# A change to a kernel

A Trainium2 kernel in raw Bass. Each change is traced through the code before it is run; then its result is given, and at the end why.

## The inputs

From the reference program:

~~~python
D_MODEL = 1024
BATCH = 1
SEQ = 256
DEPTH = 2
N_EVEN = (DEPTH + 1) // 2
N_ODD = DEPTH // 2
EPS = 1e-6
LRU_WIDTH = D_MODEL // 2
LRU_BLOCKS = 8
LRU_BLOCK = LRU_WIDTH // LRU_BLOCKS
CONV_W = 4
LRU_C = 8.0
FOX_HEADS = 8
FOX_HEAD_DIM = (D_MODEL // 2) // FOX_HEADS
FOX_WIDTH = FOX_HEADS * FOX_HEAD_DIM
Q_BLOCK = 128
EVEN_SPLITS = [LRU_WIDTH, 2 * LRU_WIDTH, 2 * LRU_WIDTH + FOX_WIDTH, 2 * LRU_WIDTH + 2 * FOX_WIDTH, 2 * LRU_WIDTH + 3 * FOX_WIDTH]
EVEN_IN = 2 * LRU_WIDTH + 3 * FOX_WIDTH + FOX_HEADS
GLA_HEADS = 4
GLA_DK = (D_MODEL // 2) // GLA_HEADS
GLA_DV = D_MODEL // GLA_HEADS
GLA_RANK = 16
GLA_TAU = 16.0
GLA_CHUNK = 64
GLA_KW = GLA_HEADS * GLA_DK
GLA_VW = GLA_HEADS * GLA_DV
ODD_SPLITS = [GLA_KW, 2 * GLA_KW, 2 * GLA_KW + GLA_VW, 2 * GLA_KW + 2 * GLA_VW]
ODD_IN = 2 * GLA_KW + 2 * GLA_VW + GLA_RANK
D_FF = 2816
N_EXPERTS = 8
TOP_K = 2
D_FF_EXPERT = 3584
N_MIXERS = 4
GROUP_W = D_MODEL // N_MIXERS
HEAD_DIM = 64
FFN_RESID = 0.5
SC_WIDTH = 3
def setup_inputs(seed=0):
    out = dict(first_inputs(seed))
    for name, value in second_inputs(seed + 1).items():
        if name != "x":
            out[name + "_2"] = value
    return out
def setup_inputs(seed=0):
    import zlib
    import numpy as np
    out = dict(_drawn_inputs(seed))
    spreads = {}
    factors = {'ev_ga_b': 8.0,
     'ev_gx_b': 8.0,
     'ev_f_b': 84.68,
     'od_gate_b': 8.159,
     'rk_k_a_2': 32.498,
     'od_head_norm': 2.757}
    for name, (base, spread) in spreads.items():
        noise = np.random.default_rng([zlib.crc32(name.encode()), seed]).standard_normal(out[name].shape)
        drawn = base * np.exp(spread * noise) if base else spread * noise
        out[name] = __import__('jax').numpy.asarray(drawn.astype(out[name].dtype))
    for name, factor in factors.items():
        out[name] = (out[name] * factor).astype(out[name].dtype)
    return out
~~~

## The kernel

This version passes the check below. Parts that the changes do not touch are left out, as marked.

~~~python
from contextlib import ExitStack
import concourse.bass as bass
from concourse import mybir
F32 = mybir.dt.float32
F32R = mybir.dt.float32r
ALU = mybir.AluOpType
ACT = mybir.ActivationFunctionType
AX = mybir.AxisListType
P = 128
S = 256
TT = S // P
D = 1024
KT = D // P
F_DENSE = 2816 // P
F_EXPERT = 3584 // P
NE = 8
RING = 6
LEAD = 3
EPS = 1e-6
LN_EPS = 1e-5
# ... lines 21 to 27 stand in the diff
def build(nc, A, out):
    ctx = ExitStack()
    with ctx:
        ctx.enter_context(nc.allow_non_contiguous_dma(reason="small parameter rows"))
        def sb(name, shape, dt=F32):
            return ctx.enter_context(nc.sbuf_tensor(name, shape, dt))
# ... lines 34 to 36 left out
        at = {"c": 0, "q": 0, "t": 0}
# ... lines 38 to 52 left out
        EV_FFN = phase("ffn", tiles=F_DENSE, experts=1, w1=A["ev_ffn_w1"], w3=A["ev_ffn_w3"], w2=A["ev_ffn_w2"])
        OD_PROJ = phase("proj", w=A["od_w_in"][0], cols=OD_COLS)
        OD_OUT = phase("out", w=A["od_w_out"][0])
        MOE = phase("ffn", tiles=NE * F_EXPERT, experts=NE, w1=A["od_exp_w1"][0], w3=A["od_exp_w3"][0],
                    w2=A["od_exp_w2"][0])
        HY = []
        for l in range(2):
            f1 = phase("ffn", tiles=F_DENSE, experts=1, w1=A["ffn1_w_gate_2"][l:l + 1],
                       w3=A["ffn1_w_up_2"][l:l + 1], w2=A["ffn1_w_down_2"][l:l + 1])
            pr = phase("proj", w=A["w_in_2"][l], cols=HY_COLS)
            ou = phase("out", w=A["w_out_2"][l])
            f2 = phase("ffn", tiles=F_DENSE, experts=1, w1=A["ffn2_w_gate_2"][l:l + 1],
                       w3=A["ffn2_w_up_2"][l:l + 1], w2=A["ffn2_w_down_2"][l:l + 1])
            HY.append((f1, pr, ou, f2))
        N_CHUNKS = at["c"]
        width = {}
        for ph in plan:
# ... lines 70 to 73 left out
        WHI = sb("whi_ring", [P, RING, 1024], F32R)
        WLO = sb("wlo_ring", [P, RING, 1024], F32R)
        XHI = sb("xhi", [P, KT, S], F32R)
        XLO = sb("xlo", [P, KT, S], F32R)
        H = sb("h", [P, TT, D])
        HID = sb("hid", [P, 2, S])
        HIDHI = sb("hidhi", [P, 2, S], F32R)
        HIDLO = sb("hidlo", [P, 2, S], F32R)
        SIL = sb("sil", [P, 2, S])
        IDENT = sb("ident", [P, P])
        ONES = sb("ones", [P, P])
        UPPER = sb("upper", [P, P])
        UPPER64 = sb("upper64", [P, P])
        STRICT64 = sb("strict64", [P, P])
        LEVEL = sb("level", [P, 6, P])
        BLOCK64 = sb("block64", [P, P])
# ... lines 90 to 96 stand in the diff
        STAT = sb("stat", [P, 84])
        ARENA = sb("arena", [P, ARENA_W])
        HN = ARENA[:, ARENA_W - 2 * D:].rearrange("p (t d) -> p t d", t=TT)
        class Carve:
            def __init__(self):
                self.at = 0
            def __call__(self, *dims, dt=F32, parts=P):
# ... lines 104 to 110 left out
                    ap = ap.rearrange("p (a b) -> p a b", a=dims[0])
                elif len(dims) == 3:
# ... lines 113 to 122 stand in the diff
        ksr_ready sct_mm sct_ready upd_ready state_ready o_ready o_ssq og_ready silug_ready
        up_in_ready lrk_ready up_mm upsig_ready pexp_in pexp_ready kk_in nrm_mm abkr_ready rows_tp rows_ready
# ... lines 125 to 128 left out
        raw_full = [sem(f"raw_full{i}") for i in range(RING)]
        gbc_full = [sem(f"gbc_full{i}") for i in range(2)]
# ... lines 131 to 185 left out
        PT = c(2, 2, P)
        AMX, ASUM, AREC = c(16), c(16), c(16)
# ... lines 188 to 193 stand in the diff
        GXX, GE, BC_, EB, ENB = c(4, S), c(4, S), c(4, S), c(4, S), c(4, S)
# ... lines 195 to 207 stand in the diff
        SGB = c(P, parts=4)
        SGG, SGBB = c(256), c(256)
        HY_EARLY = c.at
# ... lines 211 to 227 left out
        c.at = HY_EARLY
# ... lines 229 to 231 left out
        c.at = HY_DEC
        XT, LM, T1 = c(2, 512), c(2, 512), c(512)
        block = ctx.enter_context(nc.Block())
        def order(eng, name):
            n = [0]
            def link(ins):
                n[0] += 1
                ins.then_inc(s[name], 1)
                eng.wait_ge(s[name], n[0])
            return link
        def wait(eng, name, n):
            if not isinstance(n, int) or n > 0:
                eng.wait_ge(s[name], n)
        @block.sync
        def _(sp):
            def load(c_, slot, src):
                if not isinstance(c_, int) or c_ >= RING:
                    sp.wait_ge(s["lo_ready"], c_ - RING + 1)
                sp.dma_start(RAW[:, slot, :].rearrange("p (k n) -> p k n", k=src.shape[1]) if src.shape[1] * src.shape[2] == 1024
                             else RAW[:, slot, 0:src.shape[1] * src.shape[2]].rearrange("p (k n) -> p k n", k=src.shape[1]),
                             src).then_inc(raw_full[slot], 16)
            def columns(w, at_, n):
                return w[:, bass.ds(at_, n)].rearrange("(k p) n -> p k n", p=P)
            def rows(w, at_):
                return w[bass.ds(at_, P), :].rearrange("p (k n) -> p k n", k=1)
            for ph in plan:
# ... lines 258 to 266 left out
                else:
                    F = ph["tiles"] // ph["experts"]
                    w1, w3 = ph["w1"].rearrange("e k n -> e k n"), ph["w3"]
                    w2 = ph["w2"].rearrange("e f n -> (e f) n")
                    def w13(e, j, c_, slot):
                        for w in (w1, w3):
                            if isinstance(e, int):
                                src = columns(w[e], j * P, P)
                            else:
# ... lines 276 to 301 stand in the diff
        @block.gpsimd
        def _(pool):
            link = order(pool, "pool_order")
            pool.dma_start(H[:, :, :], A["x"][0].rearrange("(t p) d -> p t d", p=P)).then_inc(s["x_loaded"], 16)
            link(nc.gpsimd.memset(ROWS[:, :, :], 0.0))
            for dst, src in row_loads:
                pool.dma_start(dst, src).then_inc(s["loads_done"], 16)
            link(nc.gpsimd.memset(GA[:, :, :], 0.0))
            link(nc.gpsimd.memset(GX[:, :, :], 0.0))
            for dst, src in ((GA, A["ev_ga_w"]), (GX, A["ev_gx_w"])):
                for n in range(8):
                    o = 64 * (n % 2)
                    pool.dma_start(dst[o:o + 64, n // 2, o:o + 64], src[0, n]).then_inc(s["loads_done"], 16)
            pool.dma_start(FB[:, :], A["ev_f_b"].broadcast_to([P, 8])).then_inc(s["loads_done"], 16)
# ... lines 316 to 330 left out
            select(UPPER[:, :], ALU.is_ge, 0.0, [[1, P]], 0, -1)
            link(nc.gpsimd.tensor_tensor(UPPER64[:, :], UPPER[:, :], BLOCK64[:, :], ALU.mult))
# ... lines 333 to 340 stand in the diff
                view = LEVEL[:, lv, :].rearrange("p (b o x) -> p b o x", b=nb, o=2)
                link(nc.gpsimd.memset(view[:, :, 0, :], 0.0))
# ... lines 343 to 349 stand in the diff
                pool.dma_start(GBC[:, i % 2, :], g.rearrange("(a n) -> a n", a=1).broadcast_to([P, D]))\
                    .then_inc(gbc_full[i % 2], 16)
                if i == 0:
                    pool.wait_ge(s["mixer_done"], 1)
# ... lines 354 to 361 stand in the diff
                                     (SGW[:, :, :], A["sg_w_2"][l].rearrange("h t s -> t h s")),
                                     (SGB[:, :], A["sg_b_2"][l]),
# ... lines 364 to 392 left out
            def nxt(name, by=1):
                n[name] = n.get(name, 0) + by
                return n[name]
            return nxt
        def last_chunk(ph):
            return ph["c0"] + (KT if ph["kind"] == "out" else 3 * ph["tiles"]) - 1
# ... lines 399 to 401 left out
        def _(pe):
# ... lines 403 to 411 left out
            def x_wait(first, kt):
                if first:
                    pe.wait_ge(s["x_ready"], nxt("x_ready"))
            def project(ph, dest):
                for i, n in enumerate(ph["cols"]):
# ... lines 417 to 433 left out
                    last.then_inc(s["chunk_used"], 1)
            def output(ph):
                for kt in range(KT):
                    c_ = ph["c0"] + kt
                    wait(pe, "lo_ready", c_ + 1)
                    if kt == 0:
                        pe.wait_ge(s["x_ready"], nxt("x_ready", KT))
                    wh, wl = WHI[:, c_ % RING, :], WLO[:, c_ % RING, :]
                    for t in range(TT):
                        for a, (x, w) in enumerate(((XHI, wh), (XHI, wl), (XLO, wh))):
                            for h in range(2):
# ... lines 445 to 482 stand in the diff
                    for j in range(2):
                        for t in range(TT):
                            kt = 2 * b + j
# ... lines 486 to 530 left out
            def odd_mixer():
# ... lines 532 to 553 left out
                for n in range(4):
# ... lines 555 to 562 left out
                    for h in range(4):
                        if n:
                            last = mm(OB[t][h // 2][o:o + 64, (h % 2) * 256:(h % 2 + 1) * 256],
                                      EB[:, h, n * 64:(n + 1) * 64], ST[:, h, :], start=False, stop=True,
                                      skip_group_check=True)
# ... lines 568 to 575 left out
            def router():
                pe.wait_ge(s["x_ready"], KT * 6)
                for t in range(TT):
                    for kt in range(KT):
                        for a, x in enumerate((XHI, XLO)):
# ... lines 581 to 592 stand in the diff
                for h in R(4):
                    last = tr(BANK[2][:, h * P:(h + 1) * P], SGW[:, h, :], IDENT[:, :])
# ... lines 595 to 705 left out
            pe.wait_ge(s["loads_done"], 16 * N_LOADS)
            pe.wait_ge(s["rows_zero"], 1)
# ... lines 708 to 720 left out
            turn(OG, "og_ready")
# ... lines 722 to 728 stand in the diff
                ffn(f1)
                turn(HN, "hn_ready")
# ... lines 731 to 736 left out
        def _(act):
            nxt = counter()
            link = order(act, "act_order")
            af = nc.scalar.activation
            top = [0]
            def split_hi(c_, slot, n=1024):
                if isinstance(c_, int):
                    act.wait_ge(raw_full[slot], 16 * (c_ // RING + 1))
                    wait(act, "chunk_used", c_ - RING + 1)
                nc.scalar.copy(WHI[:, slot, 0:n], RAW[:, slot, 0:n]).then_inc(s["hi_ready"], 1)
            def ahead(c_):
                while top[0] < min(c_ + LEAD + 1, N_CHUNKS):
                    split_hi(top[0], top[0] % RING, words(top[0]))
                    top[0] += 1
            def norm():
                for t in range(TT):
                    act.wait_ge(s["h_ready"], nxt("h_ready"))
                    af(HN[:, t, :], H[:, t, :], ACT.Square, scale=D ** -0.5, accum_out=STAT[:, t:t + 1])\
                        .then_inc(s["ssq_ready"], 1)
            def gain(name):
                for b in range(4):
                    act.wait_ge(s["tp_ready"], nxt("tp_ready"))
                    for j in range(2):
                        kt = 2 * b + j
                        af(XHI[:, kt, :], BANK[4 + b][:, j * S:(j + 1) * S], ACT.Copy, scale=col(name, kt))\
                            .then_inc(s["xhi_ready"], 1)
            def project(ph):
                for i in range(len(ph["cols"])):
                    ahead(ph["c0"] + i)
# ... lines 766 to 799 stand in the diff
                    for h in range(2):
                        af(HN[:, t, h * 512:(h + 1) * 512], YB[t][h][:, :], ACT.Square, scale=D ** -0.5,
                           accum_out=STAT[:, 4 + 2 * t + h:5 + 2 * t + h]).then_inc(s["ssq_ready"], 1)
            def even_mixer():
                act.wait_ge(s["spx_ready"], 1)
                af(SPE[:, :], SPN[:, :], ACT.Exp).then_inc(s["spe_ready"], 1)
# ... lines 806 to 812 left out
                for i in range(4):
                    af(AE[:, i, :], RG[:, i, :], ACT.Exp, scale=SPR[:, i:i + 1]).then_inc(s["aexp_ready"], 1)
# ... lines 815 to 819 left out
                def copy(u):
                    act.wait_ge(s["probt_ready"], u + 1)
                    wait(act, "pv_ready", u - 1)
                    n = u % 2 + 1
                    nc.scalar.copy(PT[:, u % 2, 0:n, :], BANK[u % 2][:, 0:n * P].rearrange("p (b q) -> p b q", b=n))\
                        .then_inc(s["probt_copied"], 1)
# ... lines 826 to 918 left out
            output(OD_OUT)
# ... lines 920 to 926 stand in the diff
                norm()
# ... lines 928 to 941 left out
        def _(dve):
# ... lines 943 to 946 left out
            def mark(name):
                marks[0] += 1
                V_.memset(STAT[:, 63 + marks[0]:64 + marks[0]], 0.0).then_inc(s[name], 1)
            top = [0]
            def split_lo(slot, n=1024):
                V_.tensor_tensor(WLO[:, slot, 0:n], RAW[:, slot, 0:n], WHI[:, slot, 0:n].bitcast(F32), ALU.subtract)\
                    .then_inc(s["lo_ready"], 1)
            def ahead(c_):
                while top[0] < min(c_ + LEAD + 1, N_CHUNKS):
                    dve.wait_ge(s["hi_ready"], top[0] + 1)
                    split_lo(top[0] % RING, words(top[0]))
                    top[0] += 1
# ... lines 959 to 981 left out
            def gain(name):
                for b in range(4):
                    dve.wait_ge(s["xhi_ready"], nxt("xhi_ready", 2))
                    for j in range(2):
                        kt = 2 * b + j
                        V_.scalar_tensor_tensor(XLO[:, kt, :], BANK[4 + b][:, j * S:(j + 1) * S], col(name, kt),
                                                XHI[:, kt, :].bitcast(F32), ALU.mult, ALU.subtract)\
                            .then_inc(s["x_ready"], 1)
            def project(ph, dest):
                for i, n in enumerate(ph["cols"]):
# ... lines 992 to 994 left out
                    dve.wait_ge(s["chunk_used"], ph["c0"] + i + 1)
                    src = BANK[q % 2][:, 0:2 * n].rearrange("p (t n) -> p t n", t=TT) if row else BANK[q % 2][:, 0:S]
                    V_.tensor_copy(dst, src).then_inc(s["bank_free"], 1)
                dve.wait_ge(s["bank_free"], ph["q0"] + len(ph["cols"]))
# ... lines 999 to 1056 stand in the diff
                dve.wait_ge(gbc_full[i % 2], 16 * (i // 2 + 1))
                ngbc[0] += 1
                return i % 2
            def post(resid):
                dve.wait_ge(s["ssq_ready"], nxt("ssq_ready", 4))
                gi = gains_wait()
# ... lines 1063 to 1085 left out
            def flat_(ap):
                return ap.rearrange("p a b -> p (a b)")
# ... lines 1088 to 1209 left out
            def router():
                dve.wait_ge(s["score_ready"], 17)
                link(V_.tensor_copy(flat_(LOGITS), BANK[2][:, 0:16]))
                for t in range(TT):
# ... lines 1214 to 1230 stand in the diff
                for t in range(TT):
# ... lines 1232 to 1246 stand in the diff
                R = range
                link(V_.memset(XA[:, :, 0:4], 0.0))
# ... lines 1249 to 1429 left out
            residual(OD_OUT)
# ... lines 1431 to 1438 stand in the diff
            for t in range(TT):
                V_.scalar_tensor_tensor(H[:, t, :], H[:, t, :], STAT[:, 2 + t:3 + t], GBC[:, gi, :], ALU.mult,
# ... lines 1441 to 1487 left out
~~~

## The check

Each version is built for the chip and then run in the instruction-level simulator with its race detector on. The run must end, and the outputs must be finite and agree with the reference within bounds. A version can fail by a data race, a semaphore race, a deadlock, NaN or inf, wrong values, a read of memory that it has not written, or a refusal by the build. The simulator fills memory that was never written with NaN and refuses most reads of bytes that still belong to an earlier tile. The race detector takes semaphore waits and drains, with what follows from them, as order. Queue order serves between TensorE's matmuls and transposes, except in the row-tile case below; on another engine it does not order a compute instruction's write after an earlier compute instruction's read, whatever the distance. It also counts as data races, when nothing orders them, two engines on one PSUM bank and 32-partition quadrant, reads included; two matmuls from different row tiles of one tiling mode into one bank and quadrant; and two Pool instructions in which different Q7 cores both read or both write the same 16 partitions, the cores being counted from each operand's start partition. A wait on an engine's compute instruction covers its earlier compute instructions. Most reads of SBUF or PSUM bytes last written under another tensor's name are refused, padding included.

## Change 1, to the kernel above

~~~diff
--- before.py
+++ after.py
@@ -21,7 +21,7 @@
 GN_EPS = 1e-5 * 64
 DECAY_C = 0.6065306597126334
 NEG = -1e30
-ARENA_W = 19816
+ARENA_W = 19696
 EV_COLS = [P] * 20 + [8]
 OD_COLS = [P] * 24 + [16]
 HY_COLS = [P] * 21
@@ -90,7 +90,7 @@
         CAUSAL = sb("causal", [P, S])
         SEL = sb("sel", [8, 8, P])
         RESET = sb("reset", [P, 4 * S])
-        IOTA8 = sb("iota8", [P, NE])
+        IOTA = sb("iota", [P, P])
         ROWS = sb("rows", [P, 3, P])
         COLS = sb("cols", [P, 3, P])
         GBC = sb("gbc", [P, 2, D])
@@ -113,10 +113,13 @@
                     ap = ap.rearrange("p (a b c) -> p a b c", a=dims[0], b=dims[1])
                 return ap
         BANK = [ctx.enter_context(nc.psum_tensor(f"bank{i}", [P, 512], F32)) for i in range(8)]
+        OUTB = [BANK[2], BANK[3], BANK[6], BANK[7]]
+        XGH = XHI[:, 0:4, :].rearrange("p a b -> p (a b)").rearrange("p (k n) -> p k n", k=KT)
+        XGL = XLO[:, 0:4, :].rearrange("p a b -> p (a b)").rearrange("p (k n) -> p k n", k=KT)
         YB = [[BANK[4 + 2 * t + h] for h in range(2)] for t in range(TT)]
         names = """hi_ready lo_ready chunk_used bank_free silu_ready hid_made hid_gated hidhi_made
         hid_ready h_ready ssq_ready hn_ready tp_ready xhi_ready x_ready consts_ready cols_tp cols_ready
-        loads_done gbc_used dve_order act_order pool_order x_loaded router_ready gates_ready rows_zero
+        loads_done gbc_used dve_order act_order pool_order x_loaded router_ready gates_ready rows_zero msk_ready pos_mm flag_ready hng_ready psel_ready pg_ready pgt_tp gath_mm xgh_ready xg_ready ye_act ye_ready outt_mm outt_ready outt_act outt_tp dense_order sparse_order out_tp zero_ready
         conv_ready gates_mm sig_ready aexp_ready gelu_ready root_in root_ready spx_ready spe_ready lrk_act small_ready cum_ready cumev_ready
         score_ready logit_ready prob_ready probn_ready probt_ready probt_copied pv_ready
         lr_tp lrt_ready gate_mm nab_ready gexp_ready gexp1_ready gln_ready bcum_ready bexp_ready kdec_ready kstp_ready
@@ -188,6 +191,7 @@
         c = Carve()
         GW2 = c(512, parts=16)
         RT = c(KT, NE)
+        MOE_OVER = c.at
         OQ, OK, OV, OG = c(4, S), c(4, S), c(2, D), c(2, D)
         OLR = c(2, 16)
         LRT = c(S, parts=16)
@@ -195,13 +199,24 @@
         KSR = c(2, 512)
         SCT = c(2, 512)
         ST = c(4, 256)
+        assert MOE_OVER + NE * S + 512 + TT * NE * P + 1024 + NE * S + D + KT * S <= c.at
         GATES = c(TT, NE)
         LOGITS, GMAX, EQ1, EQ2 = c(TT, NE), c(TT, NE), c(TT, NE), c(TT, NE)
         GIDX = c(TT, NE).bitcast(mybir.dt.uint32)
         GIF = c(TT, NE)
         GSM = c(TT, 8)
         SDEC = c(4, 4)
+        MSK, POS = c(TT, NE), c(TT, NE)
+        FLAG = c(8)
+        FLAG_I = FLAG[0:1, 0:1].bitcast(mybir.dt.int32)
+        c.at = MOE_OVER
         GATE_BC = c(NE, S)
+        ZERO = c(512)
+        PSEL = c(TT * NE, P)
+        PG = c(2, 512)
+        PGT = c(NE, S)
+        YE = c(D)
+        OUTT = c(KT, S)
         c = Carve()
         UPW = c(256)
         SGW = c(4, P)
@@ -276,26 +291,26 @@
                                 src = columns(w[bass.ds(e, 1)].rearrange("e k n -> (e k) n"), j * P, P)
                             load(c_, slot % RING, src)
                             c_, slot = c_ + 1, slot + 1
-                    w13(0, 0, c0, c0)
-                    w13(0, 1, c0 + 2, c0 + 2)
-                    load(c0 + 4, (c0 + 4) % RING, rows(w2, 0))
-                    def pair(e, j, n, c_, slot):
-                        w13(e, j, c_, slot)
-                        load(c_ + 2, (slot + 2) % RING, rows(w2, (n - 1) * P))
-                        w13(e, j + 1, c_ + 3, slot + 3)
-                        load(c_ + 5, (slot + 5) % RING, rows(w2, n * P))
-                    with sp.Fori(1, F // 2) as i:
-                        pair(0, 2 * i, 2 * i, c0 + 6 * i - 1, c0 + 5)
+                    def expert(e, c_):
+                        n = F * e
+                        w13(e, 0, c_, c0)
+                        w13(e, 1, c_ + 2, c0 + 2)
+                        load(c_ + 4, (c0 + 4) % RING, rows(w2, n * P))
+                        with sp.Fori(1, F // 2) as i:
+                            b = c_ + 6 * i - 1
+                            w13(e, 2 * i, b, c0 + 5)
+                            load(b + 2, (c0 + 7) % RING, rows(w2, (n + 2 * i - 1) * P))
+                            w13(e, 2 * i + 1, b + 3, c0 + 8)
+                            load(b + 5, (c0 + 10) % RING, rows(w2, (n + 2 * i) * P))
+                        load(c_ + 3 * F - 1, (c0 + 3 * F - 1) % RING, rows(w2, (n + F - 1) * P))
+                    expert(0, c0)
                     if ph["experts"] > 1:
                         with sp.Fori(1, ph["experts"]) as e:
-                            with sp.Fori(0, F // 2) as i:
-                                pair(e, 2 * i, F * e + 2 * i, c0 + 3 * F * e + 6 * i - 1, c0 + 5)
-                    T = ph["tiles"]
-                    load(c0 + 3 * T - 1, (c0 + 3 * T - 1) % RING, rows(w2, (T - 1) * P))
+                            expert(e, c0 + 3 * F * e)
             sp.wait_ge(s["h_ready"], 2 * 11)
             sp.dma_start(out[0].rearrange("(t p) d -> p t d", p=P), H[:, :, :]).then_inc(s["out_done"], 16)
             sp.wait_ge(s["out_done"], 16)
-        gbc_list = [A["norm_final"]]
+        gbc_list = [A["norm_ffn"][1], A["norm_final"]]
         for l in range(2):
             gbc_list += [A["ffn1_post_g_2"][l], A["mix_post_g_2"][l], A["ffn2_post_g_2"][l]]
         N_LOADS = len(row_loads) + 16 + 1
@@ -333,8 +348,6 @@
             link(nc.gpsimd.tensor_tensor(STRICT64[:, :], UPPER64[:, :], IDENT[:, :], ALU.subtract))
             select(CAUSAL[:, P:2 * P], ALU.is_ge, NEG, [[-1, P]], 0, 1)
             select(SEL[:, :, :], ALU.is_equal, 0.0, [[1, 8], [0, P]], 0, -1)
-            for j in range(NE):
-                link(nc.gpsimd.memset(IOTA8[:, j:j + 1], float(j)))
             for lv in range(6):
                 half = 1 << lv
                 nb = P // (2 * half)
@@ -343,7 +356,8 @@
                 part = view[:, :, 1, :]
                 select(part, ALU.is_ge, 0.0, [[-2 * half, nb], [0, half]], 0, 1)
                 select(part, ALU.is_ge, 0.0, [[2 * half, nb], [0, half]], half - 1, -1)
-            nc.gpsimd.tensor_copy(IOTA8[:, 0:1], IOTA8[:, 0:1]).then_inc(s["consts_ready"], 1)
+            nc.gpsimd.iota(IOTA[:, :], [[1, P]], base=0, channel_multiplier=0,
+                           allow_small_or_imprecise_dtypes=True).then_inc(s["consts_ready"], 1)
             for i, g in enumerate(gbc_list):
                 if i >= 2:
                     pool.wait_ge(s["gbc_used"], i - 1)
@@ -354,8 +368,8 @@
                     pool.dma_start(GW2[:, :], A["od_gate_w2"][0]).then_inc(s["router_ready"], 16)
                     pool.dma_start(RT[:, :, :], A["od_router"][0].rearrange("(k p) e -> p k e", p=P))\
                         .then_inc(s["router_ready"], 16)
-                if i in (1, 4):
-                    l = i // 3
+                if i in (2, 5):
+                    l = (i - 2) // 3
                     pool.wait_ge(s["mixer_done"], 2 + l)
                     for dst, src in ((UPW[0:32, :], A["rk_w_up_2"][l]), (UPW[32:64, :], A["rk_a_up_2"][l]),
                                      (UPW[64:128, :], A["rk_g_up_2"][l]),
@@ -445,38 +459,103 @@
                                 last = mm(YB[t][h][:, :], x[:, kt, t * P:(t + 1) * P], w[:, h * 512:(h + 1) * 512],
                                           start=(kt == 0 and a == 0), stop=(kt == KT - 1 and a == 2))
                     last.then_inc(s["chunk_used"], 1)
-            def up(c_, slot, q, qb, first=False):
+            def up(c_, slot, q, qb, first, n):
                 wait(pe, "bank_free", q - 1)
                 for half in range(2):
                     wait(pe, "lo_ready", c_ + half + 1)
                     wh, wl = wslot((slot + half) % RING, KT)
                     for kt in range(KT):
-                        x_wait(first and half == 0, kt)
-                        for a, (w, x) in enumerate(((wh, XHI), (wh, XLO), (wl, XHI))):
-                            last = mm(BANK[qb][:, half * S:(half + 1) * S], w[:, kt, :], x[:, kt, :],
+                        if first and half == 0:
+                            pe.wait_ge(s["x_ready"], nxt("x_ready"))
+                        xh, xl = (XHI[:, kt, :], XLO[:, kt, :]) if n == S else (XGH[:, kt, :], XGL[:, kt, :])
+                        for a, (w, x) in enumerate(((wh, xh), (wh, xl), (wl, xh))):
+                            last = mm(BANK[qb][:, half * S:half * S + n], w[:, kt, :], x,
                                       start=(kt == 0 and a == 0), stop=(kt == KT - 1 and a == 2))
                     last.then_inc(s["chunk_used"], 1)
-            def down(c_, slot, t_, b, start=False, stop=False):
+            def down(c_, slot, t_, b, banks, start=False, stop=False):
                 wait(pe, "lo_ready", c_ + 1)
                 wait(pe, "hid_ready", t_ + 1)
                 wh, wl = WHI[:, slot % RING, :], WLO[:, slot % RING, :]
-                for t in range(TT):
+                for t, pair in enumerate(banks):
                     for a, (x, w) in enumerate(((HIDHI, wh), (HIDHI, wl), (HIDLO, wh))):
                         for h in range(2):
-                            last = mm(YB[t][h][:, :], x[:, b, t * P:(t + 1) * P], w[:, h * 512:(h + 1) * 512],
+                            last = mm(pair[h][:, :], x[:, b, t * P:(t + 1) * P], w[:, h * 512:(h + 1) * 512],
                                       start=(start and a == 0), stop=(stop and a == 2), skip_group_check=True)
                 last.then_inc(s["chunk_used"], 1)
-            def ffn(ph):
-                c0, q0, t0, T = ph["c0"], ph["q0"], ph["t0"], ph["tiles"]
-                up(c0, c0, q0, q0 % 2, True)
-                up(c0 + 2, c0 + 2, q0 + 1, (q0 + 1) % 2)
-                down(c0 + 4, c0 + 4, t0, t0 % 2, start=True)
+            def ffn(ph, m=0, T=None, first=True, n=S, banks=YB, start=True):
+                T = T or ph["tiles"]
+                cs, qs, ts = ph["c0"], ph["q0"], ph["t0"]
+                c_, q, t_ = cs + 6 * m, qs + 2 * m, ts + 2 * m
+                up(c_, cs, q, qs % 2, first, n)
+                up(c_ + 2, cs + 2, q + 1, (qs + 1) % 2, False, n)
+                down(c_ + 4, cs + 4, t_, ts % 2, banks, start=start)
                 with pe.Fori(0, T // 2 - 1) as i:
-                    up(c0 + 5 + 6 * i, c0 + 5, q0 + 2 + 2 * i, q0 % 2)
-                    down(c0 + 7 + 6 * i, c0 + 7, t0 + 1 + 2 * i, (t0 + 1) % 2)
-                    up(c0 + 8 + 6 * i, c0 + 8, q0 + 3 + 2 * i, (q0 + 1) % 2)
-                    down(c0 + 10 + 6 * i, c0 + 10, t0 + 2 + 2 * i, t0 % 2)
-                down(c0 + 3 * T - 1, c0 + 3 * T - 1, t0 + T - 1, (t0 + T - 1) % 2, stop=True)
+                    c_, q, t_ = cs + 6 * m + 6 * i, qs + 2 * m + 2 * i, ts + 2 * m + 2 * i
+                    up(c_ + 5, cs + 5, q + 2, qs % 2, False, n)
+                    down(c_ + 7, cs + 7, t_ + 1, (ts + 1) % 2, banks)
+                    up(c_ + 8, cs + 8, q + 3, (qs + 1) % 2, False, n)
+                    down(c_ + 10, cs + 10, t_ + 2, ts % 2, banks)
+                c_, t_ = cs + 6 * m, ts + 2 * m
+                down(c_ + 3 * T - 1, cs + 3 * T - 1, t_ + T - 1, (ts + T - 1) % 2, banks, stop=True)
+            def moe_dense():
+                for e in range(NE):
+                    for t in range(TT):
+                        i = 2 * e + t
+                        pe.wait_ge(s["gates_ready"], i + 1)
+                        mm(BANK[2 + i % 2][:, 0:P], ONES[:, :], SIL[:, i % 2, 0:P], start=True, stop=True)\
+                            .then_inc(s["gate_mm"], 1)
+                pe.wait_ge(s["zero_ready"], 1)
+                for t in range(TT):
+                    for h in range(2):
+                        mm(YB[t][h][:, :], ONES[:, :], ZERO[:, :], start=True, stop=True, skip_group_check=True)
+                with pe.Fori(0, NE) as e:
+                    ffn(MOE, F_EXPERT // 2 * e, F_EXPERT, first=False, start=False)
+            def gather(e):
+                for b in range(2):
+                    for j in range(4):
+                        kt = 4 * b + j
+                        for t in range(TT):
+                            last = mm(BANK[b][:, j * P:(j + 1) * P], HN[:, t, kt * P:(kt + 1) * P],
+                                      PSEL[:, bass.ds(NE * t + e, 1), :].rearrange("p a b -> p (a b)"),
+                                      start=(t == 0), stop=(t == TT - 1))
+                    last.then_inc(s["gath_mm"], 1)
+            def combine(e):
+                pe.wait_ge(s["ye_act"], e + 1)
+                pe.wait_ge(s["ye_ready"], e + 1)
+                for k in range(KT):
+                    last = mm(OUTB[k // 2][:, (k % 2) * S:(k % 2 + 1) * S], YE[:, k * P:(k + 1) * P],
+                              PGT[:, bass.ds(e, 1), :].rearrange("p a b -> p (a b)"), start=False, stop=True,
+                              skip_group_check=True)
+                return last
+            def moe_sparse():
+                pe.wait_ge(s["hng_ready"], 1)
+                pe.wait_ge(s["psel_ready"], 1)
+                gather(0)
+                for g in range(4):
+                    pe.wait_ge(s["pg_ready"], g + 1)
+                    for j in range(4):
+                        last = tr(BANK[2 + g % 2][:, j * P:(j + 1) * P], PG[:, g % 2, j * P:(j + 1) * P], IDENT[:, :])
+                    last.then_inc(s["pgt_tp"], 1)
+                pe.wait_ge(s["zero_ready"], 1)
+                for b in range(4):
+                    mm(OUTB[b][:, :], ONES[:, :], ZERO[:, :], start=True, stop=True, skip_group_check=True)
+                def expert(e, more):
+                    pe.wait_ge(s["xg_ready"], 2 * e + 2)
+                    ffn(MOE, F_EXPERT // 2 * e, F_EXPERT, first=False, n=P, banks=[YB[0]])
+                    if more:
+                        pe.wait_ge(s["bank_free"], MOE["q0"] + F_EXPERT + F_EXPERT * e)
+                        gather(e + 1)
+                    return combine(e)
+                with pe.Fori(0, NE - 1) as e:
+                    expert(e, True)
+                expert(NE - 1, False).then_inc(s["outt_mm"], 1)
+                pe.wait_ge(s["outt_ready"], 4)
+                for b in range(4):
+                    for j in range(4):
+                        k, t = 2 * b + j // 2, j % 2
+                        last = tr(YB[t][k // 4][:, (k % 4) * P:(k % 4 + 1) * P], OUTT[:, k, t * P:(t + 1) * P],
+                                  IDENT[:, :])
+                last.then_inc(s["outt_tp"], 1)
             def turn(src, src_ready, row=False):
                 pe.wait_ge(s[src_ready], nxt(src_ready))
                 for b in range(4):
@@ -581,12 +660,12 @@
                             last = mm(BANK[2][:, t * NE:(t + 1) * NE], x[:, kt, t * P:(t + 1) * P].bitcast(F32),
                                       RT[:, kt, :], start=(kt == 0 and a == 0), stop=(kt == KT - 1 and a == 1))
                 last.then_inc(s["score_ready"], 1)
-                for e in range(NE):
-                    for t in range(TT):
-                        i = 2 * e + t
-                        pe.wait_ge(s["gates_ready"], i + 1)
-                        mm(BANK[2 + i % 2][:, 0:P], ONES[:, :],
-                           SIL[:, i % 2, 0:P], start=True, stop=True).then_inc(s["gate_mm"], 1)
+                pe.wait_ge(s["msk_ready"], 1)
+                mm(BANK[3][:, 0:8], UPPER[:, :], MSK[:, 0, :], start=True, stop=True)
+                mm(BANK[3][:, 8:16], ONES[:, :], MSK[:, 0, :], start=True, stop=False)
+                mm(BANK[3][:, 8:16], UPPER[:, :], MSK[:, 1, :], start=False, stop=True)
+                mm(BANK[3][:, 16:24], ONES[:, :], MSK[:, 0, :], start=True, stop=False)
+                mm(BANK[3][:, 16:24], ONES[:, :], MSK[:, 1, :], start=False, stop=True).then_inc(s["pos_mm"], 1)
             def hybrid(l):
                 R = range
                 pe.wait_ge(s["vn_ready"], 2 * l + 1)
@@ -722,7 +801,13 @@
             output(OD_OUT)
             turn(HN, "hn_ready")
             router()
-            ffn(MOE)
+            nxt("x_ready", KT)
+            pe.wait_ge(s["flag_ready"], 1)
+            crowded = pe.value_load(FLAG_I, min_val=0, max_val=1)
+            with pe.If(crowded):
+                moe_dense()
+            with pe.Else():
+                moe_sparse()
             for l in range(2):
                 f1, pr, ou, f2 = HY[l]
                 turn(HN, "hn_ready")
@@ -766,34 +851,56 @@
             def output(ph):
                 for i in range(KT):
                     ahead(ph["c0"] + i)
-            def silu(q, b, c_):
-                act.wait_ge(s["chunk_used"], c_ + 1)
-                wait(act, "bank_free", q - 1)
-                af(SIL[:, b, :], BANK[b][:, 0:S], ACT.Silu).then_inc(s["silu_ready"], 1)
-            def ffn(ph):
-                c0, q0, T = ph["c0"], ph["q0"], ph["tiles"]
-                ahead(c0 + 1)
-                silu(q0, q0 % 2, c0 + 1)
-                ahead(c0 + 4)
-                silu(q0 + 1, (q0 + 1) % 2, c0 + 3)
-                base = top[0]
-                assert base == c0 + 8
+            def ffn(ph, m=0, T=None, n=S):
+                T = T or ph["tiles"]
+                cs, qs = ph["c0"], ph["q0"]
+                def split(k, m_):
+                    if isinstance(m_, int) and cs + k + 6 * m_ >= N_CHUNKS:
+                        return
+                    act.wait_ge(raw_full[(cs + k) % RING], 16 * ((cs + k) // RING + 1) + 16 * m_)
+                    act.wait_ge(s["chunk_used"], cs + k - RING + 1 + 6 * m_)
+                    split_hi(None, (cs + k) % RING)
+                def silu(t_, m_):
+                    act.wait_ge(s["chunk_used"], cs + (3 * t_ + 1 if t_ else 2) + 6 * m_)
+                    act.wait_ge(s["bank_free"], qs + t_ - 1 + 2 * m_)
+                    b = (qs + t_) % 2
+                    af(SIL[:, b, 0:n], BANK[b][:, 0:n], ACT.Silu).then_inc(s["silu_ready"], 1)
+                for k in (3, 4):
+                    split(k, m)
+                silu(0, m)
+                for k in (5, 6, 7):
+                    split(k, m)
+                silu(1, m)
                 with act.Fori(0, T // 2 - 2) as i:
-                    for j in range(2):
-                        for m in range(3):
-                            k = base + 3 * j + m
-                            act.wait_ge(raw_full[k % RING], 16 * (k // RING + 1) + 16 * i)
-                            act.wait_ge(s["chunk_used"], k - RING + 1 + 6 * i)
-                            split_hi(None, k % RING)
-                        q = q0 + 2 + j
-                        act.wait_ge(s["chunk_used"], c0 + 3 * (2 + j) + 1 + 6 * i)
-                        act.wait_ge(s["bank_free"], q - 1 + 2 * i)
-                        af(SIL[:, q % 2, :], BANK[q % 2][:, 0:S], ACT.Silu).then_inc(s["silu_ready"], 1)
-                top[0] = base + 6 * (T // 2 - 2)
-                for n in (T - 2, T - 1):
-                    ahead(c0 + 3 * n + 1)
-                    silu(q0 + n, (q0 + n) % 2, c0 + 3 * n)
-                ahead(c0 + 3 * T - 1)
+                    for j in (2, 3):
+                        for k in (2, 3, 4):
+                            split(3 * j + k, m + i)
+                        silu(j, m + i)
+                for j in (T - 2, T - 1):
+                    for k in (2, 3, 4):
+                        split(3 * j + k, m)
+                    silu(j, m)
+                split(3 * T + 2, m)
+                top[0] = min(cs + 3 * ph["tiles"] + LEAD, N_CHUNKS)
+            def moe_dense():
+                with act.Fori(0, NE) as e:
+                    ffn(MOE, F_EXPERT // 2 * e, F_EXPERT)
+            def moe_sparse():
+                def gathered(e):
+                    for b in range(2):
+                        act.wait_ge(s["gath_mm"], 2 * e + b + 1)
+                        nc.scalar.copy(XGH[:, 4 * b:4 * b + 4, :],
+                                       BANK[b][:, :].rearrange("p (k n) -> p k n", k=4)).then_inc(s["xgh_ready"], 1)
+                def expert(e, more):
+                    ffn(MOE, F_EXPERT // 2 * e, F_EXPERT, n=P)
+                    act.wait_ge(s["chunk_used"], MOE["c0"] + 3 * F_EXPERT + 3 * F_EXPERT * e)
+                    nc.scalar.copy(YE[:, 0:512], YB[0][0][:, :]).then_inc(s["ye_act"], 1)
+                    if more:
+                        gathered(e + 1)
+                gathered(0)
+                with act.Fori(0, NE - 1) as e:
+                    expert(e, True)
+                expert(NE - 1, False)
             def post(c_):
                 act.wait_ge(s["chunk_used"], c_ + 1)
                 for t in range(TT):
@@ -920,7 +1027,12 @@
             norm()
             gain("norm_ffn1")
             router()
-            ffn(MOE)
+            act.wait_ge(s["flag_ready"], 1)
+            crowded = act.value_load(FLAG_I, min_val=0, max_val=1)
+            with act.If(crowded):
+                moe_dense()
+            with act.Else():
+                moe_sparse()
             norm()
             for l in range(2):
                 f1, pr, ou, f2 = HY[l]
@@ -999,58 +1111,119 @@
             def output(ph):
                 for i in range(KT):
                     ahead(ph["c0"] + i)
-            def hidden(q, t_, qb, b, gate=None):
-                dve.wait_ge(s["silu_ready"], t_ + 1)
-                V_.tensor_tensor(HID[:, b, :], SIL[:, qb, :], BANK[qb][:, S:2 * S], ALU.mult)\
-                    .then_inc(s["bank_free"], 1)
-                dve.wait_ge(s["bank_free"], q + 1)
-                if gate is not None:
-                    V_.tensor_tensor(HID[:, b, :], HID[:, b, :], gate, ALU.mult).then_inc(s["hid_gated"], 1)
-                    dve.wait_ge(s["hid_gated"], t_ - MOE["t0"] + 1)
-                V_.tensor_copy(HIDHI[:, b, :], HID[:, b, :]).then_inc(s["hidhi_made"], 1)
-                dve.wait_ge(s["hidhi_made"], t_ + 1)
-                V_.tensor_tensor(HIDLO[:, b, :], HID[:, b, :], HIDHI[:, b, :].bitcast(F32), ALU.subtract)\
-                    .then_inc(s["hid_ready"], 1)
-            def ffn(ph):
-                c0, q0, t0, T, E = ph["c0"], ph["q0"], ph["t0"], ph["tiles"], ph["experts"]
-                F = T // E
-                g = (lambda e: GATE_BC[:, e, :]) if E > 1 else (lambda e: None)
-                def one(n, e):
-                    ahead(c0 + 3 * n + 1)
-                    hidden(q0 + n, t0 + n, (q0 + n) % 2, (t0 + n) % 2, g(e))
-                one(0, 0)
-                one(1, 0)
-                base = top[0]
-                def pair(i, gate):
-                    for j in range(2):
-                        for m in range(3):
-                            k = base + 3 * j + m
-                            dve.wait_ge(s["hi_ready"], k + 1 + 6 * i)
-                            split_lo(k % RING)
-                        n = 2 + j
-                        hidden(q0 + n + 2 * i, t0 + n + 2 * i, (q0 + n) % 2, (t0 + n) % 2, gate)
-                if E == 1:
-                    with dve.Fori(0, T // 2 - 2) as i:
-                        pair(i, None)
-                else:
-                    with dve.Fori(0, F // 2 - 1) as i:
-                        pair(i, g(0))
-                    with dve.Fori(1, E - 1) as e:
-                        with dve.Fori(0, F // 2) as i:
-                            pair(F // 2 * e - 1 + i, GATE_BC[:, bass.ds(e, 1), :].rearrange("p a b -> p (a b)"))
-                    with dve.Fori(0, F // 2 - 1) as i:
-                        pair(F // 2 * (E - 1) - 1 + i, g(E - 1))
-                top[0] = base + 6 * (T // 2 - 2)
-                one(T - 2, E - 1)
-                one(T - 1, E - 1)
-                ahead(c0 + 3 * T - 1)
-            def residual(ph):
-                dve.wait_ge(s["chunk_used"], last_chunk(ph) + 1)
+            def ffn(ph, m=0, T=None, n=S, gate=None):
+                T = T or ph["tiles"]
+                cs, qs, ts = ph["c0"], ph["q0"], ph["t0"]
+                def split(k, m_):
+                    if isinstance(m_, int) and cs + k + 6 * m_ >= N_CHUNKS:
+                        return
+                    dve.wait_ge(s["hi_ready"], cs + k + 1 + 6 * m_)
+                    split_lo((cs + k) % RING)
+                def hidden(j, m_):
+                    qb, b, t_ = (qs + j) % 2, (ts + j) % 2, ts + j + 2 * m_
+                    dve.wait_ge(s["silu_ready"], t_ + 1)
+                    V_.tensor_tensor(HID[:, b, 0:n], SIL[:, qb, 0:n], BANK[qb][:, S:S + n], ALU.mult)\
+                        .then_inc(s["bank_free"], 1)
+                    dve.wait_ge(s["bank_free"], qs + j + 1 + 2 * m_)
+                    if gate is not None:
+                        V_.tensor_tensor(HID[:, b, :], HID[:, b, :], gate, ALU.mult).then_inc(s["hid_gated"], 1)
+                        dve.wait_ge(s["hid_gated"], j + 1 + 2 * m_)
+                    V_.tensor_copy(HIDHI[:, b, 0:n], HID[:, b, 0:n]).then_inc(s["hidhi_made"], 1)
+                    dve.wait_ge(s["hidhi_made"], t_ + 1)
+                    V_.tensor_tensor(HIDLO[:, b, 0:n], HID[:, b, 0:n], HIDHI[:, b, 0:n].bitcast(F32), ALU.subtract)\
+                        .then_inc(s["hid_ready"], 1)
+                for k in (3, 4):
+                    split(k, m)
+                hidden(0, m)
+                for k in (5, 6, 7):
+                    split(k, m)
+                hidden(1, m)
+                with dve.Fori(0, T // 2 - 2) as i:
+                    for j in (2, 3):
+                        for k in (2, 3, 4):
+                            split(3 * j + k, m + i)
+                        hidden(j, m + i)
+                for j in (T - 2, T - 1):
+                    for k in (2, 3, 4):
+                        split(3 * j + k, m)
+                    hidden(j, m)
+                split(3 * T + 2, m)
+                top[0] = min(cs + 3 * ph["tiles"] + LEAD, N_CHUNKS)
+            def moe_dense():
+                link = order(dve, "dense_order")
+                for i in range(2 * NE + 1):
+                    if i < 2 * NE:
+                        if i >= 2:
+                            dve.wait_ge(s["gate_mm"], i)
+                        V_.tensor_scalar(SIL[:, i % 2, 0:P], IDENT[:, :], GATES[:, i % 2, i // 2:i // 2 + 1], None,
+                                         ALU.mult).then_inc(s["gates_ready"], 1)
+                    if i:
+                        j = i - 1
+                        dve.wait_ge(s["gate_mm"], 1 + i)
+                        link(V_.tensor_copy(GATE_BC[:, j // 2, (j % 2) * P:(j % 2 + 1) * P], BANK[2 + j % 2][:, 0:P]))
+                V_.memset(ZERO[:, :], 0.0).then_inc(s["zero_ready"], 1)
+                with dve.Fori(0, NE) as e:
+                    ffn(MOE, F_EXPERT // 2 * e, F_EXPERT,
+                        gate=GATE_BC[:, bass.ds(e, 1), :].rearrange("p a b -> p (a b)"))
+                dve.wait_ge(s["chunk_used"], last_chunk(MOE) + 1)
+                add_y()
+            def moe_sparse():
+                link = order(dve, "sparse_order")
+                gi = 0
+                dve.wait_ge(gbc_full[0], 16)
+                for t in range(TT):
+                    last = V_.tensor_tensor(HN[:, t, :], HN[:, t, :], GBC[:, gi, :], ALU.mult)
+                last.then_inc(s["hng_ready"], 1)
+                for t in range(TT):
+                    for e in range(NE):
+                        last = V_.tensor_scalar(PSEL[:, NE * t + e, :], IOTA[:, :], POS[:, t, e:e + 1], None,
+                                                ALU.is_equal)
+                last.then_inc(s["psel_ready"], 1)
+                for g in range(5):
+                    if g < 4:
+                        if g >= 2:
+                            dve.wait_ge(s["pgt_tp"], g - 1)
+                        for j in range(4):
+                            e, t = 2 * g + j // 2, j % 2
+                            last = V_.tensor_scalar(PG[:, g % 2, j * P:(j + 1) * P], IOTA[:, :], POS[:, t, e:e + 1],
+                                                    GATES[:, t, e:e + 1], ALU.is_equal, ALU.mult)
+                        last.then_inc(s["pg_ready"], 1)
+                    if g:
+                        dve.wait_ge(s["pgt_tp"], g)
+                        link(V_.tensor_copy(PGT[:, 2 * g - 2:2 * g, :], BANK[2 + (g - 1) % 2][:, :]
+                                            .rearrange("p (e n) -> p e n", e=2)))
+                V_.memset(ZERO[:, :], 0.0).then_inc(s["zero_ready"], 1)
+                def gathered(e):
+                    for b in range(2):
+                        dve.wait_ge(s["xgh_ready"], 2 * e + b + 1)
+                        V_.tensor_tensor(XGL[:, 4 * b:4 * b + 4, :], BANK[b][:, :].rearrange("p (k n) -> p k n", k=4),
+                                         XGH[:, 4 * b:4 * b + 4, :].bitcast(F32), ALU.subtract)\
+                            .then_inc(s["xg_ready"], 1)
+                def expert(e, more):
+                    ffn(MOE, F_EXPERT // 2 * e, F_EXPERT, n=P)
+                    dve.wait_ge(s["chunk_used"], MOE["c0"] + 3 * F_EXPERT + 3 * F_EXPERT * e)
+                    V_.tensor_copy(YE[:, 512:D], YB[0][1][:, :]).then_inc(s["ye_ready"], 1)
+                    if more:
+                        gathered(e + 1)
+                gathered(0)
+                with dve.Fori(0, NE - 1) as e:
+                    expert(e, True)
+                expert(NE - 1, False)
+                dve.wait_ge(s["outt_mm"], 1)
+                for b in range(4):
+                    V_.tensor_copy(OUTT[:, 2 * b:2 * b + 2, :], OUTB[b][:, :].rearrange("p (k n) -> p k n", k=2))\
+                        .then_inc(s["outt_ready"], 1)
+                dve.wait_ge(s["outt_tp"], 1)
+                add_y()
+            def add_y():
                 for t in range(TT):
                     for h in range(2):
                         hs = slice(h * 512, (h + 1) * 512)
                         last = V_.tensor_tensor(H[:, t, hs], H[:, t, hs], YB[t][h][:, :], ALU.add)
                     last.then_inc(s["h_ready"], 1)
+            def residual(ph):
+                dve.wait_ge(s["chunk_used"], last_chunk(ph) + 1)
+                add_y()
             ngbc = [0]
             def gains_wait():
                 i = ngbc[0]
@@ -1214,17 +1387,21 @@
                     link(V_.max(GMAX[:, t, :], LOGITS[:, t, :]))
                     link(V_.max_index(GIDX[:, t, :], GMAX[:, t, :], LOGITS[:, t, :]))
                     link(V_.tensor_copy(GIF[:, t, :], GIDX[:, t, :]))
-                    link(V_.tensor_scalar(EQ1[:, t, :], IOTA8[:, :], GIF[:, t, 0:1], None, ALU.is_equal))
+                    link(V_.tensor_scalar(EQ1[:, t, :], IOTA[:, 0:NE], GIF[:, t, 0:1], None, ALU.is_equal))
                     link(V_.tensor_copy(GSM[:, t, 0:1], GMAX[:, t, 0:1]))
                     link(V_.scalar_tensor_tensor(LOGITS[:, t, :], EQ1[:, t, :], NEG, LOGITS[:, t, :],
                                                  ALU.mult, ALU.add))
                     link(V_.max(GMAX[:, t, :], LOGITS[:, t, :]))
                     link(V_.max_index(GIDX[:, t, :], GMAX[:, t, :], LOGITS[:, t, :]))
                     link(V_.tensor_copy(GIF[:, t, :], GIDX[:, t, :]))
-                    link(V_.tensor_scalar(EQ2[:, t, :], IOTA8[:, :], GIF[:, t, 0:1], None, ALU.is_equal))
+                    link(V_.tensor_scalar(EQ2[:, t, :], IOTA[:, 0:NE], GIF[:, t, 0:1], None, ALU.is_equal))
                     last = V_.tensor_tensor(GSM[:, t, 1:2], GMAX[:, t, 0:1], GSM[:, t, 0:1], ALU.subtract)
                 last.then_inc(s["spx_ready"], 1)
                 dve.wait_ge(s["spe_ready"], 2)
+                link(V_.tensor_tensor(flat_(MSK), flat_(EQ1), flat_(EQ2), ALU.add))
+                mark("msk_ready")
+                dve.wait_ge(s["pos_mm"], 1)
+                link(V_.tensor_tensor(flat_(POS), BANK[3][:, 0:16], flat_(MSK), ALU.mult))
                 link(V_.tensor_scalar(GSM[:, :, 3], GSM[:, :, 2], 1.0, None, ALU.add))
                 link(V_.reciprocal(GSM[:, :, 4], GSM[:, :, 3]))
                 link(V_.tensor_tensor(GSM[:, :, 5], GSM[:, :, 2], GSM[:, :, 4], ALU.mult))
@@ -1232,15 +1409,18 @@
                     link(V_.tensor_scalar(GATES[:, t, :], EQ1[:, t, :], GSM[:, t, 4:5], None, ALU.mult))
                     link(V_.scalar_tensor_tensor(GATES[:, t, :], EQ2[:, t, :], GSM[:, t, 5:6], GATES[:, t, :],
                                                  ALU.mult, ALU.add))
-                for i in range(2 * NE + 1):
-                    if i < 2 * NE:
-                        wait(dve, "gate_mm", i) if i >= 2 else None
-                        V_.tensor_scalar(SIL[:, i % 2, 0:P], IDENT[:, :], GATES[:, i % 2, i // 2:i // 2 + 1], None,
-                                         ALU.mult).then_inc(s["gates_ready"], 1)
-                    if i:
-                        j = i - 1
-                        dve.wait_ge(s["gate_mm"], 1 + i)
-                        link(V_.tensor_copy(GATE_BC[:, j // 2, (j % 2) * P:(j % 2 + 1) * P], BANK[2 + j % 2][:, 0:P]))
+                link(V_.tensor_scalar(flat_(POS), flat_(POS), -1.0, None, ALU.add))
+                link(V_.tensor_reduce(FLAG[:, 1:2], BANK[3][:, 16:24], AX.X, ALU.max))
+                V_.tensor_scalar(FLAG[:, 0:1].bitcast(mybir.dt.int32), FLAG[:, 1:2], float(P) + 0.5, None, ALU.is_gt)\
+                    .then_inc(s["flag_ready"], 1)
+                dve.wait_ge(s["flag_ready"], 1)
+                crowded = dve.value_load(FLAG_I, min_val=0, max_val=1)
+                with dve.If(crowded):
+                    moe_dense()
+                with dve.Else():
+                    moe_sparse()
+                ngbc[0] += 1
+                mark("gbc_used")
             def bcast(t_, n):
                 return t_[:, :].rearrange("p (a b) -> p a b", a=1).broadcast_to([P, n, P])
             def hybrid(l):
@@ -1431,8 +1611,6 @@
             norm()
             gain("norm_ffn1")
             router()
-            ffn(MOE)
-            residual(MOE)
             dve.wait_ge(s["ssq_ready"], nxt("ssq_ready", TT))
             gi = gains_wait()
             rsqrt(STAT[:, 2:4], STAT[:, 0:2], STAT[:, 54:56])
~~~

### Trace

1. Hunks, in order.
- `ARENA_W` 19816 to 19696; `HN` stays the last 2048 words. `IOTA8` becomes `IOTA` [128,128], filled by a Pool `iota`.
- New views: `OUTB` = banks 2, 3, 6, 7; `XGH`/`XGL` over `XHI`/`XLO[:, 0:4]`. New semaphores.
- Carve: `MSK`, `POS`, `FLAG` are new; `GATE_BC`, `ZERO`, `PSEL`, `PG`, `PGT`, `YE`, `OUTT` overlay from `MOE_OVER`.
- SP: loads per expert. Pool: `gbc_list` gains `norm_ffn[1]` in front, indices shift.
- PE, ACT, DVE: `ffn` reworked; `moe_dense`/`moe_sparse` chosen by `FLAG`; the router adds `MSK`, `POS` and bank 3 matmuls.

2. Space. The assert sum is 2048+512+2048+1024+2048+1024+2048 = 10752. The tiles before it total 1024+1024+2048+2048+32+256+5120+1024+1024+1024 = 14624, so it holds and `GATES`, `POS`, `FLAG` lie above the overlay. SBUF: `IOTA` adds 120 words, the arena drops 120, net zero. Whether the even and hybrid carves fit below the moved `HN` is in lines left out.

3. Chunk order on SP. Expert e at `c_ = c0+84e`: w13(0) at +0,+1, w13(1) at +2,+3, w2 row 0 at +4, then i=1: +5,+6, w2 row 1 at +7, +8,+9, row 2 at +10; i=13 ends at +82; the last w2 at +83. 84 = 14·6, so slots fixed from `c0` hold. PE `ffn` with m=14e consumes +0..+4, the loop i=0..12 covers +5..+82, the last `down` +83. The two agree.

4. Splits. ACT and DVE split 3..7, the loop (12 trips) 8..79, j=26: 80..82, j=27: 83..85, then 86. The next expert starts at 84+3 = 87: contiguous. At entry `ahead` has left top at last+4 = c0+3, matching `k in (3, 4)`. `silu(0)` waits `chunk_used` cs+2, `silu(1)` cs+4, `silu(2)` cs+7: each is the count after that tile's `up`. `split(7)` waits cs+2, `split(86)` waits cs+81, reached by `up(27)` at chunks 80, 81. No cycle. `words()` is left out; the splits past the phase end use 1024 columns, and the following chunks print as 128-column projections or FFN chunks, 1024 words.

5. `x_ready` on PE: `router` waits `KT * 6` without `nxt`; the old `ffn(MOE)` took 8 counts, now `nxt("x_ready", KT)` does. Count preserved.

6. GBC. i=0 is `norm_ffn[1]` into slot 0; DVE waits `gbc_full[0]` 16, then `ngbc[0] += 1; mark("gbc_used")`. `norm_final` is i=1, slot 1, wait 16. Pool i=2 waits `gbc_used` 1, an increment on a DVE memset after the slot-0 read, which covers it. `(2, 5)` gives l=0,1. Two more marks use `STAT` columns up to 83; the number of marks is not printed.

7. Router matmuls in bank 3. Group 0:8 completes; 8:16 start then add; 16:24 start then add. Each `start` clears bits only of finished groups, data stays. Earlier DVE reads of bank 3 precede `mark("msk_ready")`; DVE reads it after `pos_mm` 1. `POS` = inclusive count·mask − 1, so unselected entries are −1. `FLAG` goes through linked steps, and every engine waits `flag_ready` before `value_load`. 512 assignments over 8 experts average 64, so the sparse branch is the likely one; a count above 128 depends on data not printed.

8. Sparse set-up. Is `HN` safe to rewrite? PE's `turn` read it before the router matmul that raised `score_ready` 17, which DVE waited for. `gather(0)` waits `hng_ready`, `psel_ready`. `XGH` overwrite on ACT waits `gath_mm`, after the router's reads on PE. `PG` slot reuse waits `pgt_tp` g−1; transposes g=2 into bank 2 wait `pg_ready` 3, which DVE issues at g=2 before the copy of group 1 but after the copy of group 0 (bank 2, at g=1). g=3 into bank 3 follows the group 1 copy likewise. The zeroing matmuls wait `zero_ready`, raised after the last `PGT` copy.

9. Accumulation of `OUTB`. The zeroing matmul sets all bits in 2, 3, 6, 7; the sparse FFN touches banks 0, 1, 4, 5 only; `combine` with `start=False` adds. In expert e, `down` starts bank 4/5 with `start=True`; previous copies out are ordered by `combine`'s waits on `ye_act`, `ye_ready`. ACT reads bank 4 and DVE bank 5. `up` for e+1 waits `xg_ready` 2e+4, after ACT's and DVE's reads of both gathered banks. `gather(e+1)` waits `bank_free` q0+28(e+1), the last hidden multiply, itself after the last silu.

10. `YE` rewrite for e+1 waits `chunk_used` at the end of expert e+1, on a matmul after `combine(e)`: ordered. `gathered(e+1)` b=0 writes `XGH` after `gath_mm`, after all `up`s of e. ACT reads bank b, then DVE waits `xgh_ready`; ACT b=1 on bank 1 overlaps DVE on bank 0, different banks. Does ACT's copy of bank 0 overlap PE's gather into bank 1? Different banks again.

11. Tail. `outt_mm`, four copies, PE waits `outt_ready` 4, transposes into 4..7 (4, 5 ordered by `ye_*`), DVE waits `outt_tp`, `add_y` raises `h_ready` twice. Afterwards ACT's `norm` writes `HN` after `h_ready`, which follows PE's gathers through `outt_tp`.

12. Same-engine write after read. In `hidden`, `HID[b]` rewrite for tile j+2: its earlier reads are the `HIDHI` copy (waited) and the `HIDLO` subtract of tile j. DVE waits `bank_free` and `hidhi_made` on tile j+1's later instructions, covering it. At expert boundaries parity continues since 28 is even. `HIDHI[b]` rewrite at tile j against PE's `down(j−2)`: `silu(j)` follows `up(j)`, which follows `down(j−2)` in PE order, also for j=0 and 1 of the next expert. `PG` slot writes overlay tiles of the odd mixer, finished before `residual(OD_OUT)`. `HN *= GBC` follows DVE's own linked waits.

13. Legality. The gather and combine matmuls are plain fp32 with a register-offset moving operand; stationaries are static. `XGH` is written by ACT as float32r and `XGL` by DVE, the same dtypes as `gain`. N=128 float32r matmuls write 128 partitions. One PSUM input per DVE op. `act.wait_ge(bank_free, qs + t_ - 1 + 2m)` is unguarded; the first FFN follows a projection, so q0 is at least 21. Whether `If`/`Else` with nested `Fori` and register-valued waits fit the register budget, the Trainium skill does not say. `link` counters inside branches use private semaphores outside any loop. In the untaken dense branch `gate_mm` waits assume a prior count of 1; ACT's `router` is left out, and a wait there on `gate_mm` cannot be seen.

14. Forecast. No printed line leaves a race, a miscount or an unwritten read in the sparse path; numerics are a one-hot gather and fp32 combine. The riskiest new access is `gather(e + 1)` into banks 0 and 1, closed by `pe.wait_ge(s["bank_free"], MOE["q0"] + F_EXPERT + F_EXPERT * e)`, with `xg_ready` closing the return. Residual risk lies in a build refusal over nested control flow and the shrunk arena. A pass is expected.

Verdict before the run: it passes the check (chance of passing: 62 in 100).

### Result

The version passed the check.

## Why change 1 passed

A near version failed with a data race:

~~~text
PsumBankConflict: PSUM bank conflict (core 0): PE WRITE(bank6) and the earlier DVE READ(bank6) both use PSUM bank 6, partitions 0-31, and nothing orders them: the earlier instruction is DVE instruction #2000 and engine PE is only synchronized with DVE instructions through #1998.
Prior Instruction I-11666 : DVE TensorCopy out=[dt.float32@arena_set+10304:[[19696, 128], [1, 512]]] in=[dt.float32@bank6_set:[[512, 128], [1, 512]]]  update:S[outt_ready]++1
[cut]
~~~

From that version to this one:

~~~diff
--- before.py
+++ after.py
@@ -550,6 +550,6 @@
                     expert(e, True)
                 expert(NE - 1, False).then_inc(s["outt_mm"], 1)
+                pe.wait_ge(s["outt_ready"], 4)
                 for b in range(4):
-                    pe.wait_ge(s["outt_ready"], b + 1)
                     for j in range(4):
                         k, t = 2 * b + j // 2, j % 2
~~~

The place most exposed is the tail of `moe_sparse`. PE transposes `OUTT` into `YB[t][k // 4]`, bank 4 + 2t + k//4, while DVE copies `OUTB` = banks 2, 3, 6, 7 out, raising `outt_ready` once per bank.

The near version waited `outt_ready` b + 1 per trip, which orders only the `OUTT` columns read. In trip b=0, j=2 gives k=1, t=0 (bank 4), but j=1 gives k=0, t=1, which is `YB[1][0]`, bank 6. The wait of 1 covers only the copy of bank 2; the copy of bank 6 is the third. The message fits: a PE write to bank 6 against a DVE TensorCopy from bank 6 that updates `outt_ready`, DVE instruction #2000, with PE synchronized only through #1998, two instructions earlier, likely the bank 2 copy.

This version puts `pe.wait_ge(s["outt_ready"], 4)` before the loop, so all four copies finish before any transpose writes bank 6 or 7. The rule is the check's: two engines on one bank and quadrant need a semaphore order. The Trainium skill, "PSUM — Partial Sum Buffer", states the same for the chip: such an overlap raises `PSUM_COLLISION` and readers can get wrong data. The overlap of `OUTB` with `YB[1]` comes from the code.

The trace in hindsight. Step 11 decided it by citing "PE waits `outt_ready` 4" before the transposes, without spelling out that banks 6 and 7 are both `OUTB` and `YB[1]`. Step 14 named `gather(e + 1)` as the riskiest access; the near run failed in the tail instead. Steps 2, 4, 6 and 13 rested on left-out lines, step 7 on a guess about routing; the near message shows the sparse branch ran. The pass settles the arena fit, the `STAT` mark columns and the build of nested `If`/`Fori`. The dense branch was likely not run, so its `gate_mm` counts stay open.

To carry over. When a new list of PSUM banks overlaps an existing one, map every destination of a loop to its bank number, and check that the wait before the first write covers the last read of that bank by another engine, not only the SBUF source being consumed.
